# A change to a kernel

A Trainium2 kernel in raw Bass. Each change is traced through the code before it is run; then its result is given, and at the end why.

## The inputs

From the reference program:

~~~python
D_MODEL = 1024
BATCH = 1
SEQ = 256
DEPTH = 2
HEAD_DIM = 64
N_Q_HEADS = 8
N_KV_HEADS = 2
GQA_GROUP = N_Q_HEADS // N_KV_HEADS
ATTN_WIDTH = N_Q_HEADS * HEAD_DIM
KV_WIDTH = N_KV_HEADS * HEAD_DIM
QKV_COLS = ATTN_WIDTH + 2 * KV_WIDTH
CONV_WIDTH = D_MODEL - ATTN_WIDTH
IN_COLS = QKV_COLS + 3 * CONV_WIDTH
D_FF = 2752
BLOCK = 128
WINDOW = 128
N_BUCKETS = 32
MAX_DISTANCE = 128
GRID_W = 64
ROPE_THETA = 10000.0
SHORT_K = 3
HYENA_EMB = 33
HYENA_FILTER_WIDTH = 64
HYENA_MIN_DECAY = math.log(1e-2) / 0.3
HYENA_MAX_DECAY = math.log(1e-2) / 1.5
EPS = 1e-6
NEG_INF = -1e30
N_EVEN = (DEPTH + 1) // 2
N_ODD = DEPTH // 2
DEPTH_2 = 1
MEM_LEN = 256
LRU_WIDTH = 512
LRU_BLOCKS = 8
LRU_BLOCK = LRU_WIDTH // LRU_BLOCKS
CONV_WIDTH_2 = 4
LRU_C = 8.0
MLA_HEADS = 8
QK_NOPE = 64
QK_ROPE = 32
QK_HEAD = QK_NOPE + QK_ROPE
V_DIM = 64
Q_LORA = 256
KV_LORA = 128
MLA_WIDTH = MLA_HEADS * V_DIM
Q_BLOCK = 128
MIX_WIDTH = LRU_WIDTH + MLA_WIDTH
OFF_Y = LRU_WIDTH
MEM_HEADS = 4
def setup_inputs(seed=0):
    out = dict(first_inputs(seed))
    for name, value in second_inputs(seed + 1).items():
        if name != "x":
            out[name + "_2"] = value
    return out
def setup_inputs(seed=0):
    import zlib
    import numpy as np
    out = dict(_drawn_inputs(seed))
    spreads = {}
    factors = {'rel_table': 3.23,
     'norm_g': 3.282,
     'a_qk_g': 8.0,
     'a_sink': 8.0,
     'b_conv_b': 7.248,
     'c_qk_g': 8.0,
     'd_conv_b': 4.168,
     'd_f_b1': 4.389,
     'd_f_b2': 4.673,
     'd_f_b3': 3.906,
     'd_f_freq': 7.364,
     'lru_b_a_2': 64.0,
     'lru_b_i_2': 64.0,
     'q_a_norm_2': 2.679,
     'mla_q_norm_2': 3.827,
     'mla_k_norm_2': 2.885,
     'mem_attn_norm_2': 8.0,
     'mem_norm_2': 8.0,
     'mem_q_norm_2': 8.0,
     'mem_k_norm_2': 8.0,
     'ffn_conv_b_2': 64.0,
     'lru_conv_b_2': 3.65,
     'lru_out_norm_2': 4.334,
     'mla_out_norm_2': 4.944,
     'ffn_norm_2': 8.0}
    for name, (base, spread) in spreads.items():
        noise = np.random.default_rng([zlib.crc32(name.encode()), seed]).standard_normal(out[name].shape)
        drawn = base * np.exp(spread * noise) if base else spread * noise
        out[name] = __import__('jax').numpy.asarray(drawn.astype(out[name].dtype))
    for name, factor in factors.items():
        out[name] = (out[name] * factor).astype(out[name].dtype)
    return out
~~~

## The kernel

This version passes the check below. Parts that the changes do not touch are left out, as marked.

~~~python
import math
import numpy as np
import concourse.bass as bass
from concourse import mybir
ACT = mybir.ActivationFunctionType
ALU = mybir.AluOpType
AXX = mybir.AxisListType.X
F32 = mybir.dt.float32
F32R = mybir.dt.float32r
I32 = mybir.dt.int32
P = 128
S = 256
D = 1024
KD = D // P
HD = 64
NFF = 22
UNIT = 8 * P
ITEM = 3 * UNIT
MOD_ROWS = ITEM // D
# ... lines 20 to 26 stand in the diff
EPS = 1e-6
MAGIC = 1.5 * 2.0 ** 23
TWO_PI = (6.28125, 0.0019350051879882812, 2 * math.pi - 6.28125 - 0.0019350051879882812)
# ... lines 30 to 33 left out
    at, out = 0, {}
# ... lines 35 to 38 left out
PARAM, N_PARAM = columns([
    ("b_mod", 144), ("norm_g", 48), ("a_qg", 1), ("a_kg", 1), ("c_qg", 1), ("c_kg", 1),
    ("sink", 8), ("bconv_w", 12), ("bconv_b", 4), ("dconv_w", 36), ("dconv_b", 12), ("skip", 4),
    ("f_b", 3), ("f_freq", 1), ("attn_norm", 8), ("lconv_w", 32), ("lconv_b", 8), ("l_ba", 8),
# ... lines 43 to 57 stand in the diff
    ffns, rows = {}, {}
    for f, (a, b, late) in enumerate([(HEAD_MODS, 20, 1), (22, 34, 1), (34, 46, 0), (46, 48, 2)]):
        n = b - a
        ffns[f] = {(k * (NFF - 1)) // n: a + k for k in range(n)}
# ... lines 62 to 68 stand in the diff
            rows.setdefault(("win0", j - 2 + r), []).append((i, r))
# ... lines 70 to 79 stand in the diff
            units.extend((n, ("ffn", f, c), UNIT * k) for k, n in enumerate(names))
            if c in MODS_OF.get(f, {}):
                items.append((("mod", MODS_OF[f][c]), ITEM))
            if (f, c) == (3, 16):
                items.append((("lru", 0), 2048))
    def proj(name, n):
        for k in range(0, n, 3):
            items.append(((name, k // 3), min(3, n - k) * UNIT))
# ... lines 88 to 99 left out
    items.insert(len(items) - 2, (("mla", 0), 2 * 768 + 2 * 256 + 512 + 512))
# ... lines 101 to 103 left out
    memory_values(1, 3)
    proj("wmq", 4)
    proj("wmo", 4)
# ... lines 107 to 113 stand in the diff
UNIT_AT = {name: i for i, (name, _, _) in enumerate(UNITS)}
WIN0_ORDER = list(range(7)) + [k + c for c in range(4) for k in (11, 15, 7)]
WIN1_ORDER = list(range(7)) + [k + c for c in range(4) for k in (11, 15)] + list(range(7, 11))
# ... lines 117 to 120 left out
class Signals:
    def __init__(self, nc, known):
        self.nc, self.known, self.now, self.sems, self.found = nc, known, {}, {}, {}
    def sem(self, family):
        if family not in self.sems:
            self.sems[family] = self.nc.alloc_semaphore(family)
        return self.sems[family]
    def mark(self, family, *key, n=1):
        self.now[family] = self.now.get(family, 0) + n
        assert (family, key) not in self.found, (family, key)
        self.found[family, key] = self.now[family]
        return self.sem(family), n
    def at(self, family, *key):
        if self.known is not None:
            return self.sem(family), self.known[family, key]
        return self.sem(family), 1
def build(nc, stream, param_d, const_d, bias_d, filter_d, x_d, mem_d, pos_d, c_d, out_d, known):
    sig = Signals(nc, known)
    mark, at = sig.mark, sig.at
# ... lines 140 to 142 left out
    WH = sb("WH", PARTS * UNIT, F32R)
    WL = sb("WL", PARTS * UNIT, F32R)
    par, con = sb("par", N_PARAM), sb("con", N_CONST)
    def chunks(name, n, dt=F32):
        return sb(name, n * S, dt)[:, :].rearrange("p (c t) -> p c t", t=S)
    X = chunks("X", KD)
    XH, XL = chunks("XH", KD, F32R), chunks("XL", KD, F32R)
    MH, ML = chunks("MH", KD, F32R), chunks("ML", KD, F32R)
    SQ = chunks("SQ", KD)
    kf_mix = sb("kf_mix", 2 * 2 * 512 + KD * S)[:, :]
# ... lines 153 to 155 left out
    PR = sb("PR", NPROJ * PW)[:, :].rearrange("p (c t) -> p c t", t=PW)
    pr_flat = PR.rearrange("p c t -> p (c t)")
    scr = sb("scr", 2 * ITEM)
    knorm, cond = sb("knorm", 8), sb("cond", D)
    modv = sb("modv", 144)
    adav = sb("adav", 2 * 3 * 16)[:, :].rearrange("p (i k c) -> p i k c", k=2, c=8)
    SG, GH, GL = chunks("SG", 2), chunks("GH", 2, F32R), chunks("GL", 2, F32R)
    hstd = sb("hstd", S)
    att = sb("att", ITEM)
# ... lines 165 to 169 left out
    tmp = chunks("tmp", 2)
    G32 = tmp[:, 1, :]
    mrope = chunks("mrope", 2)
    rel_line_d = nc.dram_tensor("rel_line", [8, 512], F32)
    bank = [nc.alloc_psum_tensor(f"bank{b}", [P, 512], F32)[:, :] for b in range(8)]
    def halves(name):
# ... lines 176 to 181 stand in the diff
    line = kf_flat[0:8, N_BIAS:N_BIAS + 512]
    posi = kf_flat[:, N_BIAS + 512:N_BIAS + 512 + S].bitcast(I32)
    lat = kf_flat[:, 0:4 * S].rearrange("p (c t) -> p c t", t=S)
    def prm(name, i=0, n=1, rows=P):
        a = PARAM[name][0] + i
        return par[0:rows, a:a + n]
    def cst(name, i=0, n=None, rows=P):
        a, w = CONST[name]
        return con[0:rows, a + i:a + i + (w if n is None else n)]
    def bst(name, rows=P):
        a, w = BIAS[name]
        return kf_flat[0:rows, a:a + w]
    def fst(name, i=0, n=None, rows=P):
        a, w = FILTER[name]
        return scr[0:rows, a + i:a + i + (w if n is None else n)]
    ones = cst("ones")
    ident = cst("ident")
    def slot(name):
        i = PLACE[name] % RING
        return ring[:, i * ITEM:i * ITEM + COLS[name]]
    def landed(name):
        if name[0] == "lru":
# ... lines 204 to 210 stand in the diff
        if name[0] == "mla":
            return [("v_product", 1)]
        last = {}
        for u, (_, item, _) in enumerate(UNITS):
# ... lines 215 to 228 left out
    def raw(u):
        _, item, col = UNITS[u]
        return slot(item)[:, col:col + UNIT]
    def part(which, u, k, m=P):
        return which[:, (u % PARTS) * UNIT + k * m:(u % PARTS) * UNIT + (k + 1) * m]
    def part_all(which, u):
        return which[:, (u % PARTS) * UNIT:(u % PARTS + 1) * UNIT]
    def low_of(u):
        return f"low_{low_engine(u)}", u
# ... lines 238 to 244 stand in the diff
    MK = [PR[:, 10, body], PR[:, 11, body], SG[:, 0, :], SG[:, 1, :]]
    k_sq = [x.rearrange("p (c t) -> p c t", t=S) for x in (cond[:, 0:512], cond[:, 512:1024])] + [SG, tmp]
    def ada(l, i):
        return adav[:, 3 * l + i, 0, :], mod_cols(l, i, 0)
# ... lines 249 to 263 left out
    def norm_sq(k, c):
        N = NORMS[k]
        return N["sq"][c] if "sq" in N else SQ[:, 4 * N.get("second", 0) + c, :]
    def norm_rstd(k):
        N = NORMS[k]
        return N["rstd"] if "rstd" in N else tmp[:, N.get("second", 0), :]
    def norm_stat(k):
        N = NORMS[k]
        e = N.get("second", 0)
        return N["stat"] if "stat" in N else bank[4 if k == "lru" else 6][:, e * S:(e + 1) * S]
    def normed(k, c):
        return ("normed" if "out" in NORMS[k] else "norm_low"), k, c
# ... lines 276 to 284 left out
    HEADS = {
# ... lines 286 to 291 left out
        N = HEADS[k]
# ... lines 293 to 295 left out
    ROPES = {"c": (cst("cos"), cst("sin"), cst("swap"), P)}
# ... lines 297 to 377 left out
    def up_units(f, c):
        return UNIT_AT["w1", f, c], UNIT_AT["w3", f, c]
    def scaled(k, c):
# ... lines 381 to 388 left out
    with nc.Block() as block:
        @block.sync
        def _(sp):
# ... lines 392 to 403 stand in the diff
                    for l in range(2):
                        if i == MODS_OF[2 * l + 1][0]:
                            sp.wait_ge(*at("low_att", "ac"[l], 3))
                            sp.wait_ge(*at("low_conv", l, 3))
                    sp.dma_start(mod_slots[k], stream[ITEM_AT[name], :, 0:n]).then_inc(sig.sem(f"mod_landed{k}"), 16)
                elif name[0] == "lru":
                    sp.wait_ge(*at("mod_read", 2 * MOD_ITEMS - 1))
# ... lines 411 to 418 stand in the diff
                    sp.dma_start(slot(name), stream[ITEM_AT[name], :, 0:n])\
# ... lines 420 to 429 stand in the diff
                    sp.wait_ge(*at("line_ready"))
                    sp.dma_start(rel_line_d.ap(), line).then_inc(*mark("line_out", n=16))
                if name == ("win0", 2):
                    sp.wait_ge(*at("mod_read", 17))
                    sp.wait_ge(*at("line_out"))
                    skew = bass.AP(rel_line_d, 1, [[1, P], [512, 8], [1, 384]])
                    sp.dma_start(rel, skew).then_inc(*mark("rel_in", n=16))
                if name == ("ffn", 2, 1):
                    sp.wait_ge(*at("mod_read", MODS_OF[2][0] - 1))
                    sp.dma_start(scr[:, 0:N_FILTER], filter_d).then_inc(*mark("filter_in", n=16))
                if name == ("ffn", 3, 4):
                    sp.wait_ge(*at("low_conv", 1, 3))
                    sp.dma_start(memt, mem_d).then_inc(*mark("mem_in", n=16))
            for m in range(KD):
                sp.wait_ge(*at("x_added", "ffn4", m))
                sp.dma_start(out_d[:, m, :], X[:, m, :]).then_inc(*mark("out_stored", m, n=16))
            sp.wait_ge(*at("out_stored", KD - 1))
        @block.tensor
        def _(pe):
            reader = {}
            def take(b, *who):
                if b in reader:
                    pe.wait_ge(*at(*reader[b]))
                reader[b] = who
            def norm(k):
                take(6, "stat_root", k)
                norm_sum(k)
# ... lines 457 to 474 left out
            def ffn(f):
                key = ("sub", f // 2, 2 * (f % 2)) if f < 4 else "ffn2"
                follows = (("sub", 0, 1), ("sub", 1, 0), ("sub", 1, 1), "attn2", None)[f]
                def up(c):
# ... lines 479 to 482 left out
                    for a, u in enumerate(up_units(f, c)):
                        o = b[:, a * S:(a + 1) * S]
                        pe.wait_ge(*at("high", u))
                        for k in range(KD):
                            pe.matmul(o, part(WH, u, k), XH[:, k, :], start=(k == 0), stop=False)
                            pe.matmul(o, part(WH, u, k), XL[:, k, :], start=False, stop=False)
                        pe.wait_ge(*at(*low_of(u)))
                        for k in range(KD):
                            last = pe.matmul(o, part(WL, u, k), XH[:, k, :], start=False, stop=(k == KD - 1))
# ... lines 492 to 498 stand in the diff
                                if k == 0:
# ... lines 500 to 505 stand in the diff
                                pe.wait_ge(*at(*normed(key, k)))
# ... lines 507 to 512 stand in the diff
                    pe.wait_ge(*at("gated", f, c))
                    def out(m):
                        return bank[m // 2][:, (m % 2) * S:(m % 2 + 1) * S]
                    if c == NFF - 1 and f == 4:
                        pe.wait_ge(*at(*low_of(u)))
                        for m in range(KD):
                            for w, x in ((WH, GH), (WH, GL), (WL, GH)):
                                last = pe.matmul(out(m), part(w, u, m), x[:, c % 2, :], start=False, stop=(w is WL),
                                                 skip_group_check=True)
                            last.then_inc(*mark("ffn_out", f, m))
                        return
                    if c == NFF - 1:
# ... lines 525 to 527 left out
                        for m in range(KD):
                            before = pe.matmul(out(m), part(WL, p, m), GH[:, (c - 1) % 2, :], start=False, stop=False,
                                               skip_group_check=True)
                            if m == KD - 1:
                                before.then_inc(*mark("ffn_down", f, c - 1))
                            for w, x in ((WH, GH), (WH, GL), (WL, GH)):
                                last = pe.matmul(out(m), part(w, u, m), x[:, c % 2, :], start=False, stop=(w is WL),
                                                 skip_group_check=True)
# ... lines 536 to 540 left out
                    for m in range(KD):
                        if c == 0 and m % 2 == 0:
                            take(m // 2, "x_added", f"ffn{f}", m + 1)
                        pe.matmul(out(m), part(WH, u, m), GH[:, c % 2, :], start=(c == 0 and m % 2 == 0), stop=False,
                                  skip_group_check=True)
# ... lines 546 to 549 left out
                    for m in range(KD):
                        last = pe.matmul(out(m), part(WL, u, m), GH[:, c % 2, :], start=False, stop=False,
                                         skip_group_check=True)
# ... lines 553 to 594 left out
            def projection(name, high, low, order=None):
# ... lines 596 to 598 left out
                def passes(j, parts, ks=None, last_ks=True):
# ... lines 600 to 602 left out
                    for p in parts:
# ... lines 604 to 610 left out
                        for t in (range(2) if tokens else (0,)):
                            for k in (ks or range(kc)):
                                if j == 0 and p != "lh":
                                    pe.wait_ge(*at(*(high(k) if p == "hh" else low(k))))
                                first, wk = opens and k == (ks or [0])[0] and t == 0, part(w, u, blk + k)
                                lhs, rhs, o = (x[:, k, t * P:(t + 1) * P], wk, bank[b][:, t * P:(t + 1) * P]) if tokens \
                                    else (wk, x[:, k, :], bank[b][:, 0:S])
                                last = pe.matmul(o, lhs, rhs, start=first, stop=(p == parts[-1] and k == kc - 1),
                                                 skip_group_check=True)
# ... lines 620 to 666 left out
            def attention(a, waits, fill=lambda h, k: None, lead=lambda: None):
                A = ATT[a]
# ... lines 669 to 934 left out
        def _(act):
            rstd_read, hstd_read = [], []
            sq_read, cursor = [], [0, 0]
            def split_to(last):
                while cursor[0] <= min(last, len(UNITS) - 1):
                    u = cursor[0]
                    act.wait_ge(*landed(UNITS[u][1]))
                    if u >= PARTS:
                        act.wait_ge(*at(*unit_used(u - PARTS)))
                    act.activation(part_all(WH, u), raw(u), ACT.Copy).then_inc(*mark("high", u))
                    cursor[0] += 1
            def load_table(func):
                act.activation(small[:, 24:25], prm("eps"), func).then_inc(*mark("table", cursor[1]))
                act.wait_ge(*at("table", cursor[1]))
                cursor[1] += 1
            def squares(k, waits):
                begin_squares(k)
                for c in range(NORMS[k]["n"]):
                    square(k, c, waits)
# ... lines 954 to 962 left out
            def root(k):
                N = NORMS[k]
                act.wait_ge(*at("stat_sum", k))
                width = {2: 256, 1: 128, 4: 512, 8: 1024}[N["n"]]
                for w in rstd_read[-1:]:
                    if k != "mla":
                        act.wait_ge(*at(*w))
                rstd_read.append(scaled(k, N["n"] - 1))
                act.activation(norm_rstd(k), norm_stat(k), ACT.Sqrt, bias=prm("eps"), scale=1.0 / width)\
                    .then_inc(*mark("stat_root", k))
# ... lines 973 to 982 left out
            def norm(k, waits, ahead=-1):
                squares(k, waits)
                load_table(ACT.Sqrt)
                root(k)
                split_to(ahead)
                highs(k)
# ... lines 989 to 1073 left out
            def middle_tap(j):
                i = WIN1_ORDER[j] - 7
                act.wait_ge(*at("product", "win1", j))
                act.activation(short_dst(j), src_of("win1", j), ACT.Identity, bias=prm("dconv_b", i),
                               scale=prm("dconv_w", 12 + i)).then_inc(*mark("middle_tap", j))
            def win1_with_head(h):
                units = {0: 14, 1: 15, 2: 16, 4: 17, 6: 18}
# ... lines 1081 to 1142 left out
            def head_root(k):
# ... lines 1144 to 1149 left out
                act.activation(hstd[o:o + 16, :], bank[HEADS[k].get("stat", 6)][o:o + 16, 0:S], ACT.Sqrt, bias=par[o:o + 16, a:a + 1],
                               scale=1.0 / HEADS[k]["width"]).then_inc(*mark("head_root", k))
            def attention(a, between=lambda h: None):
                A = ATT[a]
                n = len(A["heads"])
                ahead = len(A.get("score_banks", (4, 5)))
                def exps(h):
# ... lines 1157 to 1159 left out
                    if h >= ahead:
                        act.wait_ge(*at("probs_turned", a, h - ahead))
                    if A["sink"]:
                        act.activation(stat_cols("sink", i), neg, ACT.Exp, bias=prm("sink", h)).then_inc(*mark("sink_exped", a, h))
                    for t in range(2):
                        src = sc[:, h % 2, t, :] if A["sink"] else bank[score_bank(a, h)][:, t * S:(t + 1) * S]
                        scale = 1.0 if A["sink"] else q_rate[a][:, h, t:t + 1] if a in q_rate else A["scale"]
# ... lines 1167 to 1185 left out
                    between(h)
                    if h > 0:
                        leave(h - 1)
# ... lines 1189 to 1198 stand in the diff
                norm(("sub", l, 1), added(f"ffn{2 * l}"), ahead=first_unit(f"win{l}") + 2)
                if l == 0:
                    win0_copies()
# ... lines 1202 to 1205 left out
                splits_and_norm(f"wout{l}", 8, ("sub", l, 2))
# ... lines 1207 to 1209 left out
            act.activation(norm_rstd("mem"), norm_stat("mem"), ACT.Sqrt, bias=prm("eps"), scale=1.0 / D).then_inc(*mark("stat_root", "mem"))
            def gates(d):
                for g in range(2):
                    for c in range(4):
                        act.wait_ge(*at("lru_product", d, g, c))
                        act.activation(LRU[d]["R" if g == 0 else "I"][:, c, :], bank[c][:, 0:S], ACT.Sigmoid,
                                       bias=prm("l_ba" if g == 0 else "l_bi", 4 * d + c)).then_inc(*mark("lru_gate", d, g, c))
            def rated(func, d, c, o, what):
                act.activation(o, LRU[d]["R"][:, c, :], func, scale=rates[:, 40 + 4 * d + c:41 + 4 * d + c]).then_inc(*mark(what, d, c))
            def evict(j):
# ... lines 1220 to 1222 left out
                if j < 2:
                    act.activation(lat[:, j, :], src, ACT.Square).then_inc(*mark("cq_squared", j))
                    act.activation(proj_dst("win2", j), src, ACT.Copy, scale=prm("qa_norm", j)).then_inc(*done)
# ... lines 1226 to 1239 left out
            def keys_and_values():
                for p in range(4):
                    act.wait_ge(*at("k_product", p))
                    act.activation(k_sq[p][0:64], pair(p, 64), ACT.Square).then_inc(*mark("k_squared", p))
                    act.activation(k96_pairs[p][0:64], pair(p, 64), ACT.Copy, scale=prm("mk_nope", rows=64)).then_inc(*mark("k_copied", p))
# ... lines 1245 to 1251 left out
            for j in range(12):
                if j == 4:
                    highs("mem")
                if j == 10:
                    act.wait_ge(*at("norm_low", "mem", KD - 1))
# ... lines 1257 to 1261 left out
                if j == 11:
                    head_root("mk")
                    act.wait_ge(*at("q_var"))
                    act.activation(rates[:, 0:16], rates[:, 0:16], ACT.Sqrt).then_inc(*mark("q_root"))
# ... lines 1266 to 1329 left out
            for j in range(4):
                act.wait_ge(*at("product", "wmq", j))
                act.activation(SQ[:, j, :], src_of("wmq", j), ACT.Square).then_inc(*mark("e_squared", j))
                act.activation(proj_dst("wmq", j), src_of("wmq", j), ACT.Copy, scale=prm("memq_norm")).then_inc(*mark("act_copied", "wmq", j))
# ... lines 1334 to 1336 left out
            act.activation(rates[:, 0:8], bank[6][:, 0:8], ACT.Sqrt, bias=prm("eps"), scale=1.0 / P).then_inc(*mark("e_root"))
# ... lines 1338 to 1342 left out
        def _(pool):
# ... lines 1344 to 1348 left out
            for u, (name, _, _) in enumerate(UNITS):
                if low_engine(u) == "pool":
                    pool.wait_ge(*at("high", u))
                    pool.tensor_tensor(part_all(WL, u), raw(u), part_all(WH, u).bitcast(F32), ALU.subtract)\
                        .then_inc(*mark("low_pool", u))
                if name == ("win2", 11):
# ... lines 1355 to 1361 left out
                    for d in range(2):
                        L = LRU[d]
                        pool.wait_ge(*at("lru_mult", d))
                        pool.tensor_tensor(L["X"], L["A"], L["I"], ALU.mult).then_inc(*mark("lru_add", d))
# ... lines 1366 to 1369 left out
                        step(pool.tensor_tensor(h, h, LRU[1]["I"][:, c, :], ALU.add))
                        pool.tensor_tensor(gel[:, c, :], gel[:, c, :], h, ALU.mult).then_inc(*mark("lru_out", c))
                if name == ("w2", 2, 12):
                    pool.wait_ge(*at("filter_squared"))
                    pool.tensor_tensor(sq_f[:, 0], sq_f[:, 0], sq_f[:, 1], ALU.add).then_inc(*mark("filter_both"))
                    pool.wait_ge(*at("filter_both"))
                    pool.tensor_tensor(sq_f[:, 0, 0], sq_f[:, 0, 0], sq_f[:, 0, 1], ALU.add).then_inc(*mark("filter_power"))
        @block.vector
        def _(dve):
            steps, cursor = [0], [0]
            def link(ins):
                steps[0] += 1
                ins.then_inc(*mark("dve_step", steps[0]))
                dve.wait_ge(*at("dve_step", steps[0]))
            def split_to(last):
                while cursor[0] <= min(last, len(UNITS) - 1):
                    u = cursor[0]
                    if low_engine(u) == "dve":
                        dve.wait_ge(*at("high", u))
                        dve.tensor_tensor(part_all(WL, u), raw(u), part_all(WH, u).bitcast(F32), ALU.subtract)\
                            .then_inc(*mark("low_dve", u))
                    cursor[0] += 1
# ... lines 1392 to 1397 left out
            def norm(k, between=None):
                norm_root(k)
                norm_parts_of(k, between)
            def norm_root(k):
                dve.wait_ge(*at("stat_root", k))
                link(dve.reciprocal(norm_rstd(k), norm_rstd(k)))
            def norm_parts_of(k, between=None):
                N = NORMS[k]
                n = N["n"]
                if k[0] == "sub":
                    dve.wait_ge(*at("ada_in", k[1], k[2]))
                norm_scale(k, range(n))
                if between:
                    between()
                if "out" not in N:
                    norm_lows(k)
            def norm_scale(k, chunks):
                N = NORMS[k]
                for c in chunks:
# ... lines 1417 to 1425 stand in the diff
                    if N["shift"] is None:
                        ins = dve.tensor_tensor(xl, sq, xh, ALU.subtract)
                    else:
                        ins = dve.scalar_tensor_tensor(xl, sq, N["shift"][:, c:c + 1], xh, ALU.add, ALU.subtract)
                    ins.then_inc(*mark("norm_low", k, c))
# ... lines 1431 to 1437 stand in the diff
                if r == MOD_ROWS - 1:
                    ins.then_inc(*mark("mod_read", i))
                    mod_done(i)
            def mod_done(i):
                if i in in_done:
                    l, k = in_done[i]
                    dve.wait_ge(*at("mod_read", i))
                    dve.scalar_tensor_tensor(adav[:, 3 * l + k, 0, :], mod_cols(l, k, 1), 1.0,
                                             prm("norm_g", (3 * l + k) * 8, 8), ALU.add, ALU.mult)\
                        .then_inc(*mark("ada_in", l, k))
                if i in gate_done:
                    l, k = gate_done[i]
                    dve.wait_ge(*at("mod_read", i))
# ... lines 1451 to 1532 left out
                    link(dve.tensor_scalar(ang, ang, prm("inv"), None, ALU.mult))
# ... lines 1534 to 1614 left out
            def rope(k, first=0, n=8):
                cos, sin, _, r = ROPES[k]
                order = ROPE_ORDER[k]
                for i, j in list(enumerate(order))[first:first + n]:
# ... lines 1619 to 1625 left out
                    dve.tensor_tensor(s, s, t, ALU.add).then_inc(*mark("rotated", k, j))
            def attention(a, between=lambda h: None, after=lambda h: None, lead=lambda: None):
                A = ATT[a]
                n = len(A["heads"])
                per = P // A["dv"]
                ahead = len(A.get("score_banks", (4, 5)))
                def maxima(h):
# ... lines 1633 to 1635 left out
                    if h >= ahead:
                        dve.wait_ge(*at("exped", a, h - ahead))
                    if A["sink"]:
                        for t in range(2):
                            ins = dve.scalar_tensor_tensor(sc[:, h % 2, t, :], b[:, t * S:(t + 1) * S], A["scale"],
                                                           rel[:, h, P * t:P * t + S][:, ::-1], ALU.mult, ALU.add)
# ... lines 1642 to 1650 left out
                            ins = dve.tensor_scalar(neg, mx, -A["scale"], None, ALU.mult)
# ... lines 1652 to 1673 left out
                for h in range(n):
# ... lines 1675 to 1677 left out
                    if h + ahead < n:
                        maxima(h + ahead)
                    if h + 1 < n:
                        probs(h + 1)
                    after(h)
                if per == 1:
                    low(n - 2)
# ... lines 1685 to 1700 stand in the diff
                name = f"win{l}"
                if l == 0:
                    u0 = first_unit(name)
# ... lines 1704 to 1736 left out
                else:
                    u0 = first_unit(name)
                    def short_conv(j):
# ... lines 1740 to 1742 left out
                        dve.scalar_tensor_tensor(o[:, 0:S - 1], src[:, 1:S], prm("dconv_w", 24 + i), o[:, 0:S - 1],
                                                 ALU.mult, ALU.add).then_inc(*mark("short_conv", j))
# ... lines 1745 to 1768 left out
                    def spectra_mult(h):
# ... lines 1770 to 1779 left out
                        dve.tensor_tensor(Y[:, 1, h, :], Y[:, 1, h, :], YT, ALU.add).then_inc(*mark("spectra_mult", h))
                    def gated(c):
                        dve.wait_ge(*at("skipped", c))
                        dve.wait_ge(*at("conv_sum", c))
                        dve.scalar_tensor_tensor(X1[:, c, :], bank[CONV_BANK[c]][:, 0:S], knorm[:, c:c + 1],
                                                 VH[:, c, :], ALU.mult, ALU.add).then_inc(*mark("convolved", c))
# ... lines 1786 to 1789 left out
                    def with_head(h):
                        units = {0: 14, 1: 15, 2: 16, 4: 17, 6: 18}
# ... lines 1792 to 1817 left out
            def lru_convs(c):
                dve.wait_ge(*at("act_copied", "win2", 4 + c))
                for k in range(1, 4):
                    for d in range(2):
                        o = LRU[d]["X"][:, c, :]
                        first, tap = (3 - k, 3 - k) if d == 0 else (PADL + k, k)
# ... lines 1824 to 1881 left out
                link(dve.tensor_tensor(L["I"], L["I"], L["X"], ALU.mult))
# ... lines 1883 to 1885 left out
                link(dve.tensor_tensor(L["X"], L["R"], L["R"], ALU.mult))
# ... lines 1887 to 1940 left out
def constants():
# ... lines 1942 to 1966 left out
    inv = np.float32(10000.0) ** (-np.arange(0, 32, 2, dtype=np.float32) / np.float32(32))
    pos = np.arange(S)
    ang = np.concatenate([(pos // 64).astype(np.float32)[:, None] * inv, (pos % 64).astype(np.float32)[:, None] * inv], 1)
    rows = (np.arange(P) % 64) // 2
# ... lines 1971 to 1987 left out
def feature_cols(a):
    return a.reshape(-1, P).T
# ... lines 1990 to 1993 left out
def lay_out(i):
    f = {k: np.asarray(v) for k, v in i.items()}
    par = np.zeros((P, N_PARAM), np.float32)
    put_p = lambda name, v, at=0: put(par, PARAM, name, v, at)
    put_p("b_mod", feature_cols(f["b_mod"]))
    put_p("norm_g", feature_cols(f["norm_g"]))
    for n, src in (("a", "a_qk_g"), ("c", "c_qk_g")):
        for k, what in enumerate(("qg", "kg")):
            put_p(f"{n}_{what}", np.tile(f[src][0, k], 2)[:, None])
    put_p("sink", np.tile(f["a_sink"][0], (P, 1)))
    for name, src in (("bconv_w", "b_conv_w"), ("bconv_b", "b_conv_b"), ("dconv_w", "d_conv_w"), ("dconv_b", "d_conv_b"),
# ... lines 2005 to 2010 left out
        put_p(name, feature_cols(f[src]))
    for k in range(3):
        put_p("f_b", f[f"d_f_b{k + 1}"].T, k)
    put_p("f_freq", f["d_f_freq"].T)
    put_p("mq_norm", f["mla_q_norm_2"].T)
    put_p("mk_norm", f["mla_k_norm_2"].T)
    for name, src in (("mq_swap", "mla_q_norm_2"), ("mk_swap", "mla_k_norm_2")):
# ... lines 2018 to 2023 stand in the diff
    put_p("inv", np.concatenate([np.zeros(64, np.float32), -inv, inv, -inv, inv])[:, None])
    con, bi, fi = constants()
    put(bi, BIAS, "rel_table", f["rel_table"])
    for k in range(4):
        put(fi, FILTER, f"w{k + 1}", f[f"d_f_w{k + 1}"][0])
    blocks = {}
    for l in range(2):
# ... lines 2031 to 2036 stand in the diff
        c = padded(w2, F, D).reshape(NFF, P, D)
        for j in range(NFF + 1):
            rows = [a[:, j].reshape(P, -1), b[:, j].reshape(P, -1)] if j < NFF else []
            blocks["ffn", n, j] = np.concatenate(rows + ([c[j - 1]] if j else []), 1)
    def proj(name, w, per=3):
        a = chunked(w)
        for k in range(0, a.shape[1], per):
            blocks[name, k // per] = a[:, k:k + per]
# ... lines 2045 to 2074 left out
    stream = np.zeros((len(ITEMS), P, ITEM), np.float32)
# ... lines 2076 to 2085 left out
    for _ in range(2):
# ... lines 2087 to 2094 left out
~~~

## The check

Each version is built for the chip and then run in the instruction-level simulator with its race detector on. The run must end, and the outputs must be finite and agree with the reference within bounds. A version can fail by a data race, a semaphore race, a deadlock, NaN or inf, wrong values, a read of memory that it has not written, or a refusal by the build. The simulator fills memory that was never written with NaN and refuses most reads of bytes that still belong to an earlier tile. The race detector takes semaphore waits and drains, with what follows from them, as order. Queue order serves between TensorE's matmuls and transposes, except in the row-tile case below; on another engine it does not order a compute instruction's write after an earlier compute instruction's read, whatever the distance. It also counts as data races, when nothing orders them, two engines on one PSUM bank and 32-partition quadrant, reads included; two matmuls from different row tiles of one tiling mode into one bank and quadrant; and two Pool instructions in which different Q7 cores both read or both write the same 16 partitions, the cores being counted from each operand's start partition. A wait on an engine's compute instruction covers its earlier compute instructions. Most reads of SBUF or PSUM bytes last written under another tensor's name are refused, padding included.

## Change 1, to the kernel above

~~~diff
--- before.py
+++ after.py
@@ -20,7 +20,7 @@
 MOD_ITEMS = 9 * D // (MOD_ROWS * P)
 RING = 3
 PARTS = 4
-HEAD_MODS = 6
+HEAD_MODS = 5
 PADL, PADR = 3, 3
 PW = S + PADL + PADR
 NPROJ = 19
@@ -43,15 +43,14 @@
     ("l_bi", 8), ("l_lam", 8), ("qa_norm", 2), ("kva_norm", 1), ("mq_norm", 1), ("mk_norm", 1), ("mq_swap", 1), ("mk_swap", 1), ("mk_nope", 1),
     ("lru_norm", 4), ("mla_norm", 4), ("mem_attn_norm", 8), ("mem_norm", 8), ("memq_norm", 1),
     ("memk_norm", 1), ("ffn_norm", 8), ("fconv_w", 3 * 2 * NFF), ("fconv_b", 2 * NFF),
-    ("eps", 1), ("inv", 1), ("halfpi", 1)])
+    ("eps", 1), ("inv", 1), ("halfpi", 1), ("c_col", 8)])
 CONST, N_CONST = columns([
     ("ones", P), ("ident", P), ("ind2", 8 * 16), ("ind1", 8 * 16), ("indt", 8 * P), ("swap", P), ("krswap", 32),
     ("cf", 2 * S), ("sf", 2 * S), ("ci", 2 * S), ("si", 2 * S), ("cos", S), ("sin", S)])
 BIAS, N_BIAS = columns([("rel_table", 8), ("onehot", 512), ("mask", 512)])
 FILTER, N_FILTER = columns([("z", S), ("w1", 64), ("w2", 64), ("w3", 64), ("w4", 1024), ("decay", 2 * 512)])
 def mod_plan():
-    slot = {i: i for i in range(HEAD_MODS)}
-    slot.update({i: i % 4 for i in range(HEAD_MODS, 20)})
+    slot = {i: i % 4 for i in range(HEAD_MODS, 20)}
     slot.update({20: 0, 21: 4})
     slot.update({i: i % 4 for i in range(22, 34)})
     slot.update({i: 2 + i % 2 for i in range(34, 48)})
@@ -62,7 +61,8 @@
         for c, i in ffns[f].items():
             for r in range(MOD_ROWS):
                 h = 2 * c + late + r
-                rows.setdefault((f, h // 2, h % 2), []).append((i, r))
+                if MOD_ROWS * i + r >= 2 * KD:
+                    rows.setdefault((f, h // 2, h % 2), []).append((i, r))
     win = {3: 20, 6: 21}
     for j, i in win.items():
         for r in range(MOD_ROWS):
@@ -70,10 +70,14 @@
     return slot, ffns, rows, win
 MOD_SLOT, MODS_OF, MOD_ROW_AT, WIN_MODS = mod_plan()
 def stream_plan():
-    items = [(("mod", i), ITEM) for i in range(HEAD_MODS)]
+    items = []
     units = []
     def ffn(f):
         for c in range(NFF + 1):
+            if (f, c) == (0, 0):
+                items.extend((("head", k), 2 * D) for k in range(3))
+            if (f, c) == (0, 1):
+                items.extend((("head", k), 2 * D) for k in range(3, KD))
             names = [("w1", f, c), ("w3", f, c)] if c < NFF else []
             names += [("w2", f, c - 1)] if c > 0 else []
             items.append((("ffn", f, c), UNIT * len(names)))
@@ -107,7 +111,7 @@
     ffn(4)
     return items, units
 ITEMS, UNITS = stream_plan()
-WEIGHTS = [name for name, _ in ITEMS if name[0] not in ("mod", "lru")]
+WEIGHTS = [name for name, _ in ITEMS if name[0] not in ("head", "mod", "lru")]
 PLACE = {name: i for i, name in enumerate(WEIGHTS)}
 COLS = dict(ITEMS)
 ITEM_AT = {name: i for i, (name, _) in enumerate(ITEMS)}
@@ -176,6 +180,11 @@
         return (MH, ML) if name in ("a", "wout0", "c", "wout1", "wmk") else (XH, XL)
     mod_slots = [scr[:, 0:ITEM], scr[:, ITEM:2 * ITEM], pr_flat[:, 0:ITEM], att[:, :], kf_mix[:, 0:ITEM],
                  ring[:, (RING - 1) * ITEM:RING * ITEM]]
+    head_slots = [scr[:, a:a + 2 * D] for a in (0, 2048, 4096)] + [pr_flat[:, a:a + 2 * D] for a in (0, 2048)] + \
+        [att[:, 0:2 * D], kf_mix[:, 0:2 * D], kf_mix[:, 2 * D:4 * D]]
+    head_before = {0: 1, 1: 2, 2: 4, 3: 5, 4: 7}
+    cond_col = knorm
+    SHIFT_BANK = (0, 1, 2, 3, 5, 7, 0, 1)
     rel = scr[:, ITEM:2 * ITEM].rearrange("p (h m) -> p h m", m=384)
     sc = scr[:, 0:1024].rearrange("p (a q k) -> p a q k", a=2, q=2)
     MV = cond[:, :].rearrange("p (t n) -> p t n", t=2)
@@ -204,7 +213,7 @@
             return at("lru_landed")
         if name[0] == "mod":
             k = MOD_SLOT[name[1]]
-            return sig.sem(f"mod_landed{k}"), 16 * sum(MOD_SLOT[i] == k for i in range(name[1] + 1))
+            return sig.sem(f"mod_landed{k}"), 16 * sum(MOD_SLOT[i] == k for i in range(HEAD_MODS, name[1] + 1))
         i = PLACE[name]
         return sig.sem(f"slot_landed{i % RING}"), 16 * (i // RING + 1)
     def item_read(name):
@@ -238,7 +247,7 @@
     def mod_cols(l, i, k):
         a = l * 72 + (i * 3 + k) * 8
         return modv[:, a:a + 8]
-    in_done = {8 * (3 * l + i) + 5: (l, i) for l in range(2) for i in range(3)}
+    in_done = {8 * (3 * l + i) + 5: (l, i) for l in range(2) for i in range(3) if l + i > 0}
     gate_done = {8 * (3 * l + i) + 7: (l, i) for l in range(2) for i in range(3)}
     memt = scr[:, 4 * S:(4 + KD) * S].rearrange("p (c t) -> p c t", t=S)
     body = slice(PADL, PADL + S)
@@ -392,12 +401,19 @@
             sp.dma_start(par[:, :], param_d).then_inc(*mark("par_in", n=16))
             sp.dma_start(cond[:, :], c_d.partition_broadcast(P)).then_inc(*mark("c_in", n=16))
             sp.dma_start(con[:, 0:2 * P], const_d[:, 0:2 * P]).then_inc(*mark("ones_in", n=16))
+            sp.dma_start(X, x_d).then_inc(*mark("x_in", n=16))
             for name, n in ITEMS:
-                if name[0] == "mod":
+                if name[0] == "head":
+                    sp.dma_start(head_slots[name[1]], stream[ITEM_AT[name], :, 0:n]).then_inc(*mark(f"head_landed{name[1]}", n=16))
+                elif name[0] == "mod":
                     i = name[1]
                     k = MOD_SLOT[i]
-                    for p in [p for p in range(i) if MOD_SLOT[p] == k][-1:]:
-                        sp.wait_ge(*at("mod_read", p))
+                    before = [p for p in range(HEAD_MODS, i) if MOD_SLOT[p] == k]
+                    if before:
+                        sp.wait_ge(*at("mod_read", before[-1]))
+                    else:
+                        sp.wait_ge(*at("scale_row", head_before[k]))
+                        sp.wait_ge(*at("shift_sum", head_before[k]))
                     if i == WIN_MODS[6]:
                         sp.wait_ge(*at("line_out"))
                         sp.wait_ge(*at("pos_angle"))
@@ -411,8 +427,6 @@
                     sp.dma_start(att[:, 0:n], stream[ITEM_AT[name], :, 0:n]).then_inc(*mark("lru_landed", n=16))
                 else:
                     i = PLACE[name]
-                    if i == RING - 1:
-                        sp.wait_ge(*at("mod_read", HEAD_MODS - 1))
                     if i >= RING:
                         for w in item_read(WEIGHTS[i - RING]):
                             sp.wait_ge(*at(*w))
@@ -420,10 +434,9 @@
                         .then_inc(sig.sem(f"slot_landed{i % RING}"), 16)
                 if name == ("ffn", 0, 3):
                     sp.dma_start(con[:, 2 * P:N_CONST], const_d[:, 2 * P:N_CONST]).then_inc(*mark("con_in", n=16))
-                if name == ("mod", 1):
-                    sp.dma_start(X, x_d).then_inc(*mark("x_in", n=16))
                 if name == ("ffn", 0, 2):
-                    sp.wait_ge(*at("mod_read", 4))
+                    sp.wait_ge(*at("scale_row", 6))
+                    sp.wait_ge(*at("shift_sum", 6))
                     sp.dma_start(kf_flat[0:32, 0:N_BIAS], bias_d).then_inc(*mark("bias_in", n=16))
                     sp.dma_start(posi, pos_d.partition_broadcast(P)).then_inc(*mark("pos_in", n=16))
                 if name == ("ffn", 0, 14):
@@ -492,7 +505,17 @@
                         last.then_inc(*mark("w1_used" if a == 0 else "ffn_up", f, c))
                 def first_up(b):
                     units = list(enumerate(up_units(f, 0)))
+                    def lows(k):
+                        for a, u in units:
+                            pe.wait_ge(*at(*normed(key, k)))
+                            last = pe.matmul(b[:, a * S:(a + 1) * S], part(WH, u, k), XL[:, k, :], start=False,
+                                             stop=(k == KD - 1), skip_group_check=True)
+                            if k == KD - 1:
+                                last.then_inc(*mark("w1_used" if a == 0 else "ffn_up", f, 0))
                     for k in range(KD):
+                        if f == 0:
+                            for c in {0: range(4)}.get(k, range(k + 1, k + 2) if 3 <= k < 7 else ()):
+                                shift(c)
                         pe.wait_ge(*at("norm_high", key, k))
                         for a, u in units:
                             for which, w in ((WH, ("high", u)), (WL, low_of(u))):
@@ -500,6 +523,12 @@
                                     pe.wait_ge(*at(*w))
                                 pe.matmul(b[:, a * S:(a + 1) * S], part(which, u, k), XH[:, k, :],
                                           start=(which is WH and a == 0 and k == 0), stop=False, skip_group_check=True)
+                        if f == 0 and k >= 2:
+                            lows(k - 2)
+                    if f == 0:
+                        lows(KD - 2)
+                        lows(KD - 1)
+                        return
                     for a, u in units:
                         for k in range(KD):
                             if a == 0:
@@ -507,6 +536,16 @@
                             last = pe.matmul(b[:, a * S:(a + 1) * S], part(WH, u, k), XL[:, k, :], start=False,
                                              stop=(k == KD - 1), skip_group_check=True)
                         last.then_inc(*mark("w1_used" if a == 0 else "ffn_up", f, 0))
+                def shift(c):
+                    pe.wait_ge(*at(f"head_landed{c}"))
+                    if c == 0:
+                        pe.wait_ge(*at("cond_col"))
+                    w = head_slots[c][:, D:2 * D].rearrange("p (k m) -> p k m", k=KD)
+                    take(SHIFT_BANK[c], "shift", c)
+                    for k in range(KD):
+                        last = pe.matmul(bank[SHIFT_BANK[c]][:, c:c + 1], w[:, k, :], cond_col[:, k:k + 1], start=(k == 0), stop=(k == KD - 1),
+                                         skip_group_check=True)
+                    last.then_inc(*mark("shift_sum", c))
                 def down(c):
                     u = UNIT_AT["w2", f, c]
                     pe.wait_ge(*at("high", u))
@@ -1189,10 +1228,29 @@
                 leave(n - 1)
             act.wait_ge(*at("par_in"))
             act.wait_ge(*at("c_in"))
+            act.activation(cond_col[:, :], prm("c_col", 0, KD), ACT.Silu).then_inc(*mark("cond_col"))
             act.activation(cond[:, :], cond[:, :], ACT.Silu).then_inc(*mark("cond"))
+            def shift(c):
+                act.wait_ge(*at("shift_sum", c))
+                act.activation(modv[:, c:c + 1], bank[SHIFT_BANK[c]][:, c:c + 1], ACT.Identity, bias=prm("b_mod", c)).then_inc(*mark("shift", c))
+            def high(c):
+                act.wait_ge(*at("shift", c))
+                act.wait_ge(*at("scaled", ("sub", 0, 0), c))
+                act.activation(XH[:, c, :], norm_sq(("sub", 0, 0), c), ACT.Identity, bias=modv[:, c:c + 1])\
+                    .then_inc(*mark("norm_high", ("sub", 0, 0), c))
             for l in range(2):
                 if l == 0:
-                    norm(("sub", 0, 0), lambda c: [("x_in",)], ahead=up_units(0, 0)[1])
+                    squares(("sub", 0, 0), lambda c: [("x_in",)])
+                    load_table(ACT.Sqrt)
+                    root(("sub", 0, 0))
+                    for c in range(4):
+                        shift(c)
+                        if c == 2:
+                            split_to(up_units(0, 0)[1])
+                    for c in range(KD):
+                        if c >= 4:
+                            shift(c)
+                        high(c)
                 else:
                     norm(("sub", 1, 0), added("ffn1"), ahead=up_units(2, 0)[1] + 1)
                 ffn(2 * l)
@@ -1417,9 +1475,9 @@
                     o = N["out"][:, c, :] if "out" in N else norm_sq(k, c)
                     dve.scalar_tensor_tensor(o, N["src"][:, c, :], N["gain"][:, c:c + 1], norm_rstd(k),
                                              ALU.mult, ALU.mult).then_inc(*mark(*scaled(k, c)))
-            def norm_lows(k):
+            def norm_lows(k, chunks=None):
                 N = NORMS[k]
-                for c in range(N["n"]):
+                for c in chunks or range(N["n"]):
                     dve.wait_ge(*at("norm_high", k, c))
                     xh, xl = (x[:, N["at"] + c, :] for x in N.get("into", (XH, XL)))
                     sq, xh = norm_sq(k, c), xh.bitcast(F32)
@@ -1431,7 +1489,7 @@
             def mod_row(i, r):
                 w = mod_slots[MOD_SLOT[i]][:, r * D:(r + 1) * D]
                 col = MOD_ROWS * i + r
-                if r == 0:
+                if r == (1 if i == HEAD_MODS else 0):
                     dve.wait_ge(*landed(("mod", i)))
                 ins = dve.tensor_tensor_reduce(w, w, cond[:, :], 1.0, prm("b_mod", col), ALU.mult, ALU.add,
                                                accum_out=modv[:, col:col + 1])
@@ -1685,16 +1743,30 @@
                 low(n // per - 1)
             dve.wait_ge(*at("par_in"))
             dve.wait_ge(*at("cond"))
-            for i in range(HEAD_MODS):
-                for r in range(MOD_ROWS):
-                    mod_row(i, r)
-                if i == 2:
-                    norm_root(("sub", 0, 0))
+            first = ("sub", 0, 0)
+            def scale_row(c):
+                dve.wait_ge(*at(f"head_landed{c}"))
+                w = head_slots[c][:, 0:D]
+                dve.tensor_tensor_reduce(w, w, cond[:, :], 1.0, prm("b_mod", KD + c), ALU.mult, ALU.add,
+                                         accum_out=modv[:, KD + c:KD + c + 1]).then_inc(*mark("scale_row", c))
+            def head_scaled(c):
+                dve.wait_ge(*at("scale_row", c))
+                link(dve.scalar_tensor_tensor(adav[:, 0, 0, c:c + 1], modv[:, KD + c:KD + c + 1], 1.0, prm("norm_g", c),
+                                              ALU.add, ALU.mult))
+                norm_scale(first, range(c, c + 1))
+            for c in range(3):
+                scale_row(c)
+            norm_root(first)
+            for c in range(3):
+                head_scaled(c)
+            split_to(up_units(0, 0)[1])
+            for c in range(3, KD):
+                scale_row(c)
+                head_scaled(c)
+                norm_lows(first, range(c - 3, c - 2))
+            norm_lows(first, range(KD - 3, KD))
             for l in range(2):
-                if l == 0:
-                    split_to(up_units(0, 0)[1])
-                    norm_parts_of(("sub", 0, 0))
-                else:
+                if l == 1:
                     norm(("sub", 1, 0), lambda: split_to(up_units(2, 0)[1]))
                 ffn(2 * l)
                 norm(("sub", l, 1))
@@ -2018,6 +2090,7 @@
         g = f[src][0]
         put_p(name, np.concatenate([g[:64], np.roll(g[64:], 16), np.roll(g[64:], 16)])[:, None])
     put_p("mk_nope", np.concatenate([f["mla_k_norm_2"][0, :64], np.ones(32, np.float32)])[:, None])
+    put_p("c_col", feature_cols(f["c"]))
     put_p("eps", np.full((P, 1), EPS))
     put_p("halfpi", np.full((P, 1), math.pi / 2))
     inv = np.float32(10000.0) ** (-np.arange(0, 32, 2, dtype=np.float32) / np.float32(32))
@@ -2031,6 +2104,11 @@
         m = f["w_mod"][l].T.reshape(MOD_ITEMS, MOD_ROWS, P, D).transpose(0, 2, 1, 3)
         for k in range(MOD_ITEMS):
             blocks["mod", MOD_ITEMS * l + k] = m[k]
+    w = f["w_mod"][0]
+    shift = w[:, :D].reshape(KD, P, KD, P).transpose(2, 1, 0, 3)
+    scale = w[:, D:2 * D].T.reshape(KD, P, D)
+    for k in range(KD):
+        blocks["head", k] = np.concatenate([scale[k], shift[k].reshape(P, D)], 1)
     def ffn(n, w1, w3, w2):
         F = NFF * P
         a, b = chunked(padded(w1, D, F)), chunked(padded(w3, D, F))
~~~

### Trace

1. Hunks in order.
- `HEAD_MODS` 6→5; new param `c_col` (8 columns).
- `mod_plan`: items 0..4 vanish, item 5 gets slot 5%4=1; rows with column ≥16 only.
- `stream_plan`: head items 0..2 before ("ffn",0,0), 3..7 before ("ffn",0,1); `WEIGHTS` excludes head.
- `head_slots` in scr, pr_flat, att, kf_mix; `head_before`; `cond_col = knorm`; `SHIFT_BANK`.
- `landed` counts from `HEAD_MODS`; `in_done` drops (0,0).
- SP: X load moved up; head DMAs; first use of a mod slot waits on `scale_row`/`shift_sum`; ring-slot-2 wait removed; bias/pos load waits on head 6.
- PE: `lows`, `shift` (fp32 matmuls into one column of banks 0,1,2,3,5,7,0,1).
- ACT: `cond_col`, `shift`, `high`.
- DVE: `scale_row`, `head_scaled`, chunked `norm_lows`, `mod_row` landing wait.
- Host: `c_col`, head blocks.

2. Slots and columns. ITEM=3072, scr has 6144 columns. Heads 0,1,2 sit at scr 0..2048, 2048..4096, 4096..6144. Heads 3,4 sit at pr_flat 0..4096; PR holds 19·262=4978. Head 5 is att 0..2048. Heads 6,7 are kf_mix 0..4096; kf_mix holds 2048+2048=4096, exactly enough.
Mod slot 0 (scr 0..3072) covers heads 0,1 and waits on head 1. Slot 1 (3072..6144) covers heads 1,2 and waits on head 2. Slot 2 (pr 0..3072) covers heads 3,4 and waits on head 4. Slot 3 waits on head 5, slot 4 on head 7. `scale_row` and `shift_sum` are issued in rising c on DVE and PE, and a wait covers the engine's earlier instructions. These overwrites are ordered.
Slot 5 (ring slot 2) is no longer in `MOD_SLOT`, so the removed `i == RING - 1` wait guarded nothing that remains.

3. Mod plan for ffn 0: a=5, b=20, n=15, c=(21k)//15 = 0,1,2,4,…,19. Item 5 comes at c=0 with late=1. Row r=0 has column 15 <16 and is dropped (the shift matmul gives it). Rows r=1,2 land at h=2,3. The landing wait moves to r==1 for i==5. For slot 1 the count is 16·1 for item 5 and 32 for item 9. Columns 0..7 come from ACT `shift`, 8..15 from `scale_row`, 16 onward from mod rows. No column is missed or written twice.

4. Deadlock through the SP order? The order is head0..2, ffn(0,0), mod 5, head3..7, ffn(0,1). Mod 5 blocks SP until `scale_row` 2 and `shift_sum` 2.
- DVE `scale_row(0..2)` needs only `cond` and heads 0..2, all issued earlier.
- PE `shift(0..2)` at k=0 needs heads 0..2 and `cond_col`. `take` on banks 0..2 finds no reader unless the earlier PE norm set one; the printed `norm` uses bank 6.
- The PE norm sum before it needs ACT squares, which need `x_in`, now issued at the top.
SP therefore proceeds, and PE `shift(3)` gets head 3.

5. Deadlock among ACT, PE, DVE? ACT runs shift 0,1,2, splits units 0,1 (item ffn(0,0), already issued), shift 3, then high(0..3).
PE at k=3 issues shift(4) before waiting on `norm_high` 3, and at k=2 `lows(0)` needs `norm_low` 0, after scaled 3 on DVE. At k=4,5,6 come shift 5,6,7. ACT's shift(c) for c≥4 needs `shift_sum` c, issued at k=c−1, after `lows(c-4)` of trip c−2. That `norm_low` follows scaled c−1 and `norm_high` c−4, neither dependent on shift c. At k=7 `lows(5)` needs DVE's final `norm_lows(5..7)`. No cycle forms. Mod 6 (slot 2) waits on `shift_sum` 4, after ffn(0,1) in SP order, and nothing before PE k=3 needs later items.

6. PSUM banks. `take(0,"shift",6)` waits on ACT `shift` 0, and `take(1,"shift",7)` on shift 1. `down(0)` takes banks 0..3 and so waits on shifts 6,7,2,3. The up bank `b` for c=0 is chosen in left-out lines; banks 4 and 6 are the ones `SHIFT_BANK` avoids. If up(1) takes bank 5, `take` waits on shift 4. Whether bank 7 is taken by its next user is not printed. Each shift group starts with `start=(k == 0)` in a bank with no open group, so no bits of an open group are cleared. In `b`, one start at a==0,k==0 clears the bank; a==1 overwrites clear bits; interleaved `lows` accumulate.

7. Same-engine neighbours. `head_scaled` waits on `scale_row` c before reading modv, and `link` orders adav before `norm_scale`. ACT `high` waits on `shift` c before using modv as bias. DVE `norm_lows` reads the shift column after `norm_high`, which followed `shift`. `norm_scale` overwrites SQ after `norm_root`, which waited on `stat_root`, itself after `stat_sum`. `ada_in` (0,0) is no longer waited on, since `norm_parts_of` for it is gone. DVE writes columns 0..1024 of a head slot while PE reads 1024..2048: disjoint. `knorm` is written by ACT before PE reads it (`cond_col` wait), and its hyena use is far later.

8. The bias and position load at ("ffn",0,2). It writes `kf_flat[0:32, 0:N_BIAS]` with N_BIAS=8+512+512=1032, and `posi` at columns 1544..1800 on all partitions. The old wait `mod_read` 4 ties kf_flat to kf_mix from column 0; its definition is left out. Both ranges lie in head 6 (0..2048), and SP waits on `scale_row` 6 and `shift_sum` 6. `line` at 1032..1544 is also in head 6; its writer is left out but depends on `bias_in`. Head 7 is untouched. PE reaches shift(6) at k=5 without needing ffn(0,2), which SP has already issued in any case.

9. Head slots overlapping other early users? `SQ`, `tmp`, `X` are separate tensors. PR pads (3 columns each side) are overwritten by heads 3,4 up to column 4096, whereas the old slot reached 3072. Where the pads are zeroed is left out; mod items 6, 10, 14 and 18 overwrite pr 0..3072 anyway, so pad zeroing there must come later. A pad memset issued early for pads beyond 3072 (chunks 11..15) would conflict, but no printed line shows one. The same holds for kf_mix 3072..4096.

10. Values. `shift[c][p,k,m] = w[k·128+p, c·128+m]`, and `c_col[p,k] = c[k·128+p]`; lhsT.T@rhs sums over p and k, giving feature c·128+m on partition m, matching `b_mod` column c. `scale[c][p,:] = w[:, D+c·128+p]` dotted with broadcast cond matches column 8+c. Operands are plain F32 in SBUF, with a one-column F32 output; the Trainium skill does not say that a one-column fp32 matmul is refused. SBUF grows by 32 bytes per partition.

11. Weighing. No printed line shows an unordered access or a cycle. The riskiest new access is the reuse of banks 0 and 1 by shift 6 and 7, closed by `take(SHIFT_BANK[c], "shift", c)`, followed by the bias load over head 6, closed by the waits on `scale_row` 6 and `shift_sum` 6. Open points are the unprinted bank choices for up and the region beyond column 3072 in PR and kf_mix. The forecast is a pass.

Verdict before the run: it passes the check (chance of passing: 66 in 100).

### Result

The version passed the check. It also gave the right result on a Trainium2 chip.

## Why change 1 passed

A near version failed with a data race:

~~~text
PsumBankConflict: PSUM bank conflict (core 0): Activation READ(bank7) and the earlier PE WRITE(bank7) both use PSUM bank 7, partitions 0-31, and nothing orders them: the earlier instruction is PE instruction #24 and engine Activation is only synchronized with PE instructions through #16.
Prior Instruction I-530 :  PE Matmult out=[dt.float32@bank7_set+1:[[512, 128], [1, 1]]] in=[dt.float32@knorm_set+7:[[8, 128], [1, 1]], dt.float32@scr_set+3968:[[6144, 128], [1, 128]]] start_tensor_calc=False stop_tensor_calc=True tile_size=(128, 128) tile_position=(0, 0)  update:S[shift_sum]++1
[cut]
~~~

From that version to this one:

~~~diff
--- before.py
+++ after.py
@@ -185,4 +185,5 @@
     head_before = {0: 1, 1: 2, 2: 4, 3: 5, 4: 7}
     cond_col = knorm
+    SHIFT_BANK = (0, 1, 2, 3, 5, 7, 0, 1)
     rel = scr[:, ITEM:2 * ITEM].rearrange("p (h m) -> p h m", m=384)
     sc = scr[:, 0:1024].rearrange("p (a q k) -> p a q k", a=2, q=2)
@@ -512,6 +513,4 @@
                             if k == KD - 1:
                                 last.then_inc(*mark("w1_used" if a == 0 else "ffn_up", f, 0))
-                    if f == 0:
-                        take(7, "shift", KD - 1)
                     for k in range(KD):
                         if f == 0:
@@ -543,6 +542,7 @@
                         pe.wait_ge(*at("cond_col"))
                     w = head_slots[c][:, D:2 * D].rearrange("p (k m) -> p k m", k=KD)
+                    take(SHIFT_BANK[c], "shift", c)
                     for k in range(KD):
-                        last = pe.matmul(bank[7][:, c:c + 1], w[:, k, :], cond_col[:, k:k + 1], start=(k == 0), stop=(k == KD - 1),
+                        last = pe.matmul(bank[SHIFT_BANK[c]][:, c:c + 1], w[:, k, :], cond_col[:, k:k + 1], start=(k == 0), stop=(k == KD - 1),
                                          skip_group_check=True)
                     last.then_inc(*mark("shift_sum", c))
@@ -1233,5 +1233,5 @@
             def shift(c):
                 act.wait_ge(*at("shift_sum", c))
-                act.activation(modv[:, c:c + 1], bank[7][:, c:c + 1], ACT.Identity, bias=prm("b_mod", c)).then_inc(*mark("shift", c))
+                act.activation(modv[:, c:c + 1], bank[SHIFT_BANK[c]][:, c:c + 1], ACT.Identity, bias=prm("b_mod", c)).then_inc(*mark("shift", c))
             def high(c):
                 act.wait_ge(*at("shift", c))
~~~

The weakest place is the handover from PE `shift(c)` to ACT `shift(c)`. PE issues `shift(0)` to `shift(3)` back to back, while ACT reads column c after waiting only on `shift_sum` c.

In the near version every shift wrote `bank[7][:, c:c + 1]`. The message shows the result: ACT is synchronized with PE through #16, and the matmul #24 (I-530, output `bank7_set+1`, the last of `shift(1)`, eight matmuls later) is unordered with it. The read is likely ACT `shift(0)` at column 0. `take(7, "shift", KD - 1)` ran once before the loop and ordered nothing between the shifts.

The deciding rule is in the message and in the Trainium skill, "PSUM — Partial Sum Buffer": two engines on one bank and quadrant collide even at different columns, so the guard goes by bank.

This version gives shifts 0 to 5 separate banks through `SHIFT_BANK = (0, 1, 2, 3, 5, 7, 0, 1)`. Only shifts 6 and 7 reuse a bank, and `take(SHIFT_BANK[c], "shift", c)` makes PE wait there for ACT's `shift` 0 and 1. In `down`, `take(m // 2, ...)` waits for shifts 6, 7, 2 and 3. No chip run of the near version is shown (not run); the skill page reports a collision error and wrong reads for such an overlap.

The trace in hindsight. Step 6 decided it, and step 11 named `take(SHIFT_BANK[c], "shift", c)` as the closing line. The trace did not state why the first six shifts need separate banks.

Step 3 is false in "the shift matmul gives it": column 15 is written by `scale_row(7)` through `accum_out=modv[:, KD + c:KD + c + 1]`, while the shift matmuls give columns 0 to 7. Dropping that row is still right.

Steps 6, 8 and 9 rested on left-out lines: the bank `b`, the next user of bank 7, `kf_flat`, the pads. The pass settles that none of these races or spoils values, and that the one-column fp32 matmul of step 10 builds.

To carry over. When a change has TensorE write several small results into columns of PSUM while ScalarE reads earlier ones, check for each read that no later matmul into the same bank and quadrant can be in flight; different columns do not separate them, a different bank or a wait on the reader does.
